# A change to a kernel

A Trainium2 kernel in raw Bass. Each change is traced through the code before it is run; then its result is given, and at the end why.

## The inputs

From the reference program:

~~~python
D_MODEL = 1024
BATCH = 1
SEQ = 256
DEPTH = 1
SSD_HEADS = 16
SSD_HEAD_DIM = 64
SSD_INNER = SSD_HEADS * SSD_HEAD_DIM
SSD_GROUPS = 2
SSD_STATE = 128
SSD_CONV = 4
SSD_CHUNK = 128
CONV_CH = SSD_INNER + 2 * SSD_GROUPS * SSD_STATE
SB_HEADS = 8
SB_HEAD_DIM = 64
SB_INNER = SB_HEADS * SB_HEAD_DIM
SB_BLOCK = 128
N_BRANCH = 2
MEM_LEN = 256
XA_HEADS = 4
XA_HEAD_DIM = 128
XA_INNER = XA_HEADS * XA_HEAD_DIM
N_EXPERTS = 32
TOP_K = 4
D_FF = D_MODEL
SWIGLU_LIMIT = 7.0
SWIGLU_ALPHA = 1.702
MOE_BLOCK = 256
EPS = 1e-6
SPLIT_Z = SSD_INNER
SPLIT_XBC = SPLIT_Z + CONV_CH
SPLIT_DT = SPLIT_XBC + SSD_HEADS
SPLIT_Q = SPLIT_DT + SB_INNER
SPLIT_K = SPLIT_Q + SB_INNER
SPLIT_V = SPLIT_K + SB_INNER
N_IN = SPLIT_V + N_BRANCH * D_MODEL
kernel_name = "hybrid_ssd_stickbreak_moe_block"
~~~

The reference program's inputs, by name, type and shape:

~~~text
x: float32 [1, 256, 1024]
mem: float32 [1, 256, 1024]
g_mix: float32 [1, 1024]
w_in: float32 [1, 1024, 6160]
conv_w: float32 [1, 4, 1536]
conv_b: float32 [1, 1536]
dt_bias: float32 [1, 16]
a_log: float32 [1, 16]
d_skip: float32 [1, 16]
g_ssd: float32 [1, 1024]
w_ssd_out: float32 [1, 1024, 1024]
w_sb_out: float32 [1, 512, 1024]
w_out: float32 [1, 1024, 1024]
g_xattn: float32 [1, 1024]
g_mem: float32 [1, 1024]
w_xq: float32 [1, 1024, 512]
w_xkv: float32 [1, 1024, 1024]
w_xo: float32 [1, 512, 1024]
g_moe: float32 [1, 1024]
w_router: float32 [1, 1024, 32]
b_router: float32 [1, 32]
w_gu: float32 [1, 32, 1024, 2048]
b_gu: float32 [1, 32, 2048]
w_down: float32 [1, 32, 1024, 1024]
b_down: float32 [1, 32, 1024]
g_final: float32 [1024]
~~~

## The kernel

This version passes the check below. Parts that the changes do not touch are left out, as marked.

~~~python
from contextlib import ExitStack
import numpy as np
import concourse.bass as bass
from concourse import mybir
F32 = mybir.dt.float32
F32R = mybir.dt.float32r
BF16 = mybir.dt.bfloat16
U32 = mybir.dt.uint32
I32 = mybir.dt.int32
ALU = mybir.AluOpType
ACT = mybir.ActivationFunctionType
AX = mybir.AxisListType
P = 128
D = 1024
T = 256
TB = T // P
KD = D // P
EPS = 1e-6
H_SSD, PD, NST, GRP = 16, 64, 128, 2
CONV = 4
NCB = (D + 2 * GRP * NST) // P
H_SB, DH = 8, 64
SB_IN = H_SB * DH
H_XA, DX = 4, 128
# ... lines 25 to 28 left out
COL_Q = COL_DT + H_SSD
# ... lines 30 to 33 left out
CH = 2048
# ... lines 35 to 74 left out
    before = EMPTIED[:EMPTIED.index(n) + 1]
# ... lines 76 to 80 left out
RING_SPLIT = RING - 2 * SPLIT - 1
# ... lines 82 to 130 left out
    return HALVED <= quad <= LAST_WHOLE
def pair_sem(m):
    return home(m) - home(m) % 2 if whole(m // 2) else home(m)
def pair_filled(m):
    if m == ONCE:
        return 16
    return 16 * sum(i != ONCE and pair_sem(i) == pair_sem(m) and not (whole(i // 2) and i % 2)
                    for i in range(m + 1 if not whole(m // 2) else m - m % 2 + 1))
# ... lines 139 to 147 stand in the diff
SQUARED = {"x": 1, "y": 5, "mem": 7, "h1": 8, "h2a": 9, "h2b": 10, "final0": 11, "final1": 12}
ROW_MIX, ROW_XATTN, ROW_MEM, ROW_SSD = 0, KD, 2 * KD, 3 * KD
ROW_CW = 4 * KD
# ... lines 151 to 157 stand in the diff
        def sb(name, shape, dt=F32):
            return ctx.enter_context(nc.sbuf_tensor(name, shape, dt))
        def sem(name):
            return ctx.enter_context(nc.semaphore(name))
        def aligned():
            return -(-nc.sbuf_base // 32) * 32
        aligned_of = {}
        ring_at = aligned()
# ... lines 166 to 170 left out
        once = nc.alloc_sbuf_tensor_at("once", [P, 2, CH], F32, offset=h_at)
        xT_hi = nc.alloc_sbuf_tensor_at("xT_hi", [P, KD, T], F32R, offset=ring_at + RING_SPLIT * CH * 4)
        xT_lo = nc.alloc_sbuf_tensor_at("xT_lo", [P, KD, T], F32R, offset=nT_at)
        w_parts = nc.alloc_sbuf_tensor_at("w_parts", [P, SPLIT, 2, CH], F32R, offset=ring_at + HALF_SLOT * CH * 4)
# ... lines 175 to 181 left out
        aligned_of["qT"] = aligned()
        qT = sb("qT", [P, H_SB // 2, T])
        spare_quad = nc.alloc_sbuf_tensor_at("spare_quad", [P, 4, CH], F32, offset=spare_at)
        aligned_of["xs"] = aligned()
# ... lines 186 to 190 left out
        gates_at = aligned()
# ... lines 192 to 194 left out
        kv_quad = nc.alloc_sbuf_tensor_at("kv_quad", [P, 4, CH], F32, offset=kv_at)
        aligned_of["scr"] = aligned()
        scr = sb("scr", [P, 4, 512])
        aligned_of["junk"] = aligned()
        junk_t = sb("junk", [P, 2 * TB * TABW])
        pcol = sb("pcol", [P, ROWS])
# ... lines 201 to 210 left out
        head_rows = sb("head_rows", [P, 3, H_SSD])
# ... lines 212 to 220 left out
        rsm = sb("rsm", [P, 8])
        xas = sb("xas", [P, 3, 2 * H_XA])
        mask = sb("mask", [P, TB, NE], BF16)
        ones_b = sb("ones_b", [P, P], BF16)
        strict_b = sb("strict_b", [P, P], BF16)
        gate_d = sb("gate_d", [P, TB, NE])
        gateT = sb("gateT", [2 * NE, TB, P])
        cnt_f = sb("cnt_f", [P, 1])
        cnt_i = sb("cnt_i", [P, 1], I32)
        w_dt = nc.alloc_sbuf_tensor_at("w_dt", [P, KD, H_SSD], F32, offset=aligned_of["xs"])
        w_dt_hi, w_dt_lo = (nc.alloc_sbuf_tensor_at(f"w_dt_{part}", [P, KD, H_SSD], F32R,
                                                    offset=aligned_of["junk"] + i * KD * H_SSD * 4)
                            for i, part in enumerate(("hi", "lo")))
        mem_lo = nc.alloc_sbuf_tensor_at("mem_lo", [P, KD, T], F32R, offset=aligned_of["xs"])
        mem_hi = nc.alloc_sbuf_tensor_at("mem_hi", [P, KD, T], F32R, offset=kv_at)
        sb_hi = nc.alloc_sbuf_tensor_at("sb_hi", [P, SB_IN // P, T], F32R, offset=aligned_of["qT"])
        sb_lo = nc.alloc_sbuf_tensor_at("sb_lo", [P, SB_IN // P, T], F32R, offset=aligned_of["scr"])
        o_hi, o_lo = (nc.alloc_sbuf_tensor_at(f"o_{name}", [P, H_XA, T], F32R,
                                              offset=aligned_of["scr"] + i * H_XA * T * 4)
                      for i, name in enumerate(("hi", "lo")))
        kT = kv[:, 0:D].rearrange("p (c t) -> p c t", t=T)
        v = kv[:, D:].rearrange("p (b d) -> p b d", b=TB)
        scr2 = small[:, 0:1024].rearrange("p (a b) -> p a b", a=2)
# ... lines 244 to 246 left out
        junk = junk_t[:].bitcast(BF16)
        z = xbuf[:, 0:TB * D].rearrange("p (b d) -> p b d", b=TB)
        xw = xbuf[:, TB * D:TB * D + D]
        merged = z
        xdt = xn
        memx = xn
        xkT = xn[:, 0, :].rearrange("p (c t) -> p c t", t=T)
        xv = xn[:, 1, :].rearrange("p (b d) -> p b d", b=TB)
        dfac_hi, dfac_lo = (nc.alloc_sbuf_tensor_at(f"dfac_{part}", [P, 2, 512], F32R,
                                                    offset=gates_at + i * 2 * 512 * 4)
# ... lines 257 to 263 stand in the diff
        dtT = scr[0:H_SSD, 2, 0:T]
        gfac = scr2
        SBC = 3 * P
        xcf = xcT[:].rearrange("p c t -> p (c t)")
        sp = [xcf[:, 768 * i:768 * (i + 1)].rearrange("p (a b) -> p a b", a=2) for i in range(2)]
        wsb = [xcf[:, 768 * (2 + i):768 * (3 + i)].rearrange("p (a b) -> p a b", a=2) for i in range(2)]
        xqT = kT
        hn2 = xn
# ... lines 272 to 276 left out
        hn_hi = nc.alloc_sbuf_tensor_at("hn_hi", [P, TB, D], F32R, offset=h_at)
        hn_lo = nc.alloc_sbuf_tensor_at("hn_lo", [P, TB, D], F32R, offset=xn_at)
        back_hi, back_lo = (nc.alloc_sbuf_tensor_at(f"back_{part}", [P, TB, SW], F32R, offset=xbuf_at + i * TB * SW * 4)
                            for i, part in enumerate(("hi", "lo")))
        first_hot = nc.alloc_sbuf_tensor_at("first_hot", [P, TB, GE * SLOTS], F32R, offset=aligned_of["scr"] + 512 * 4)
# ... lines 282 to 295 left out
        onehot_r = nc.alloc_sbuf_tensor_at("onehot_r", [P, TB, GE, SLOTS], F32R, offset=aligned_of["scr"])
# ... lines 297 to 317 left out
        def quadrant(i):
            return slice(NE * i, NE * i + NE)
        ps = ctx.enter_context(nc.psum_tensor("ps", [P, 8, 512], F32))
        x_in, prm_in, dtw_in, mem_in, late_in, moe_in = map(
            sem, ("x_in", "prm_in", "dtw_in", "mem_in", "late_in", "moe_in"))
        fin_done, fin_out = sem("fin_done"), sem("fin_out")
        slot_full = [sem(f"slot_full{i}") for i in range(RING_SPLIT)]
        pair_full = [sem(f"pair_full{i}") for i in range(PAIRS)]
        over_full = [sem(f"over_full{i}") for i in range(OLD_PAIRS)]
        chunk_used = sem("chunk_used")
        consts = sem("consts")
        sq_done = sem("sq_done")
        rstd, mean_sq = sem("rstd"), sem("mean_sq")
        hi_ready, xhi_ready, xlo_ready = sem("hi_ready"), sem("xhi_ready"), sem("xlo_ready")
# ... lines 332 to 338 stand in the diff
        tap_out, conv_done, silu_done = sem("tap_out"), sem("conv_done"), sem("silu_done")
        stripe_out = {"act": sem("stripe_out_act"), "dve": sem("stripe_out_dve"), "conv": conv_done}
        dt_hi, dt_lo, dt_chan, dt_taken = map(sem, ("dt_hi", "dt_lo", "dt_chan", "dt_taken"))
        dt_proj, dt_raw, dt_log, a_ready, da_ready, d_lo_ready = map(
            sem, ("dt_proj", "dt_raw", "dt_log", "a_ready", "da_ready", "d_lo_ready"))
        cs_done, cs_exp, cb_done = map(sem, ("cs_done", "cs_exp", "cb_done"))
        xs_tr, xs_out, xdt_ready = sem("xs_tr"), sem("xs_out"), sem("xdt_ready")
        d_ready, seg_done, e_ready, g_ready, ydiag = map(
            sem, ("d_ready", "seg_done", "e_ready", "g_ready", "ydiag"))
        y_taken = sem("y_taken")
        xw_ready, st_done, st_out, yoff_done, yoff_taken = map(
            sem, ("xw_ready", "st_done", "st_out", "yoff_done", "yoff_taken"))
        silu_z, gate_sig, y_full = sem("silu_z"), sem("gate_sig"), sem("y_full")
        sb_lg, sb_log, sb_sp, sb_acc, sb_min, sb_w, sb_wm, sb_o, sb_out = map(
            sem, ("sb_lg", "sb_log", "sb_sp", "sb_acc", "sb_min", "sb_w", "sb_wm", "sb_o", "sb_out"))
        xa_lg, xa_max, xa_exp, xa_prob, xa_tr, xa_trout, xa_o, xa_oout, xa_olo = map(
            sem, ("xa_lg", "xa_max", "xa_exp", "xa_prob", "xa_tr", "xa_trout", "xa_o", "xa_oout", "xa_olo"))
        xq_half, xq_out, xa_trout_dve, xo_half, h2_added, h2_act, h2_dve, deviation = map(
            sem, ("xq_half", "xq_out", "xa_trout_dve", "xo_half", "h2_added", "h2_act", "h2_dve", "deviation"))
        rt_done, rt_max, rt_exp, rt_mask, rk_done, rk_ready, gt_out = map(
            sem, ("rt_done", "rt_max", "rt_exp", "rt_mask", "rk_done", "rk_ready", "gt_out"))
        hot_ready, gathered, gather_out = sem("hot_ready"), sem("gathered"), sem("gather_out")
        gl_ready, gu_read, sg_ready, act_ready = map(
            sem, ("gl_ready", "gu_read", "sg_ready", "act_ready"))
        ht_done, ht_out, at_done, at_out, yb_ready, comb_done, y_done, yb_last, up_ready, \
            gatehot_made, sel_ready = map(
            sem, ("ht_done", "ht_out", "at_done", "at_out", "yb_ready", "comb_done", "y_done",
                  "yb_last", "up_ready", "gatehot_made",
                  "sel_ready"))
        hot_kept = sem("hot_kept")
        dve_step, act_step = sem("dve_step"), sem("act_step")
        out_sem, out_ready = sem("out_sem"), sem("out_ready")
        tail_full, seeded, once_in = sem("tail_full"), sem("seeded"), sem("once_in")
        rounded, hn_lo_ready = sem("rounded"), sem("hn_lo_ready")
        block = ctx.enter_context(nc.Block())
        def low_part(eng, ops, name, m, tiles=range(KT)):
            eng.wait_ge(slot_full[slot(m)], filled(m))
            for k in tiles:
                eng.wait_ge(hi_ready, hi_count(m, k))
                c = slice(k * SW, (k + 1) * SW)
                ops.tensor_tensor(w_lo[:, m % SPLIT, c], ring_slot(m)[:, c], w_hi[:, m % SPLIT, c],
                                  ALU.subtract).then_inc(lo_ready[name], 1)
# ... lines 381 to 384 left out
        def _(sp_):
# ... lines 386 to 404 left out
            def first_free(q):
# ... lines 406 to 411 left out
                    sp_.wait_ge(lo_ready[eng], count)
                    sp_.wait_ge(chunk_used, products_done(FIRST["xq"]))
                elif r == KV_QUAD and not late:
                    sp_.wait_ge(xa_lg, H_XA)
                    sp_.wait_ge(chunk_used, products_done(FIRST["xv"]))
                    sp_.wait_ge(xa_o, 2)
                elif r == KV_QUAD:
                    sp_.wait_ge(stripe_out["dve"], emptied(FIRST["sb_out"] + 2)[1])
# ... lines 420 to 430 stand in the diff
                        sp_.wait_ge(lo_ready[eng], count)
                if m == 0:
                    half = LO_HALF * SW
# ... lines 434 to 446 stand in the diff
                    sp_.dma_start(wr[:].rearrange("p (c k) n -> p c k n", k=4),
                                  w_router[0].rearrange("(c p k) n -> p c k n", p=P, k=4)).then_inc(late_in, 16)
                    sp_.dma_start(gmoe[:].rearrange("p (c k) -> p c k", k=4),
                                  g_moe[0].rearrange("(c p k) -> p c k", p=P, k=4)).then_inc(late_in, 16)
                    sp_.dma_start(brt[:], b_router[0].partition_broadcast(P)).then_inc(late_in, 16)
                if m == CHUNK_AT[(FIRST["gate"] + 3, 1)]:
                    sp_.wait_ge(ydiag, 8)
                    sp_.wait_ge(xw_ready, 1)
                    sp_.dma_start(memx[:], mem_rows).then_inc(mem_in, 16)
# ... lines 456 to 467 left out
            def pair_free(m):
                if m < dn_at(0, 0):
                    first_free(home(m))
                elif m == ONCE:
                    sp_.wait_ge(seeded, TB)
                    sp_.wait_ge(tr_done, 4 * TR_H2 + 4)
# ... lines 474 to 525 left out
        def _(pool):
# ... lines 527 to 536 left out
            nc.gpsimd.memset(ident[:], 0.0).then_inc(consts, 1)
            nc.gpsimd.memset(ones[:], 1.0).then_inc(consts, 1)
            nc.gpsimd.memset(nones, -1.0).then_inc(consts, 1)
            nc.gpsimd.memset(eps[:], EPS)
            nc.gpsimd.memset(mhalf[:], -0.5).then_inc(consts, 1)
            pool.wait_ge(consts, 4)
            nc.gpsimd.affine_select(out=ident[:], in_=ident[:], compare_op=ALU.not_equal, fill=1.0, base=0,
                                    pattern=[[-1, P]], channel_multiplier=1).then_inc(consts, 1)
            for dst, src, pat, cm, op in ((u_incl, ones, 1, -1, ALU.is_ge), (u_strict, ones, 1, -1, ALU.is_gt),
                                          (l_strict, ones, -1, 1, ALU.is_gt), (nl_incl, nones, -1, 1, ALU.is_ge)):
                nc.gpsimd.affine_select(out=dst[:], in_=src[:], compare_op=op, fill=0.0, base=0,
                                        pattern=[[pat, P]], channel_multiplier=cm).then_inc(consts, 1)
            nc.gpsimd.iota(iota_s[:], pattern=[[1, SLOTS]], base=1, channel_multiplier=0,
                           allow_small_or_imprecise_dtypes=True).then_inc(consts, 1)
            nc.gpsimd.iota(iota_e[:], pattern=[[1, NE]], base=0, channel_multiplier=0,
                           allow_small_or_imprecise_dtypes=True).then_inc(consts, 1)
            low_part(pool, nc.gpsimd, "pool", 0, tiles=range(LO_HALF, KT))
            for m in range(LO_DVE, 9):
                low_part(pool, nc.gpsimd, "pool", m)
            for i in range(4):
                one = ident[quadrant(i), quadrant(i)]
                if i:
                    pool.wait_ge(consts, 5 + 4 + 2 + 2 * i)
                nc.gpsimd.tensor_copy(identx[quadrant(i), 0:NPASS * NE].rearrange("p (a e) -> p a e", e=NE),
                                      one.unsqueeze(1).broadcast_to([NE, NPASS, NE])).then_inc(consts, 1)
                pool.wait_ge(consts, 5 + 4 + 2 + 2 * i + 1)
                nc.gpsimd.tensor_copy(identx[quadrant(i), NPASS * NE:], one[:, 0:TABW - NPASS * NE]).then_inc(consts, 1)
            pool.wait_ge(consts, 5 + 4 + 2 + 4 * 2)
            nc.gpsimd.tensor_copy(ones_b[:], ones[:]).then_inc(consts, 1)
            nc.gpsimd.tensor_copy(strict_b[:], u_strict[:]).then_inc(consts, 1)
            pool.wait_ge(late_in, 48)
            nc.gpsimd.tensor_tensor(wr[:], wr[:], gmoe[:].unsqueeze(2).broadcast_to([P, KD, NE]),
                                    ALU.mult).then_inc(consts, 1)
# ... lines 570 to 584 left out
            nc.gpsimd.tensor_tensor(back_lo[:], hn2[:, :, SW:], back_hi[:], ALU.subtract).then_inc(hn_lo_ready, 1)
            pool.wait_ge(rounded, 3)
            nc.gpsimd.tensor_tensor(hn_lo[:], hn2[:], hn_hi[:], ALU.subtract).then_inc(hn_lo_ready, 1)
# ... lines 588 to 591 left out
        def _(pe):
            mm = nc.tensor.matmul
            xT, memT2, sbT2, oT2 = (xT_hi, xT_lo), (mem_hi, mem_lo), (sb_hi, sb_lo), (o_hi, o_lo)
            def stripe(n, src, parts=(0, 1), tr=None, tiles=None, blocks=range(TB)):
# ... lines 596 to 602 left out
                for c in parts if kt > 4 else (0,):
                    if tr is not None and c:
                        pe.wait_ge(xlo_ready, XLO[tr][1])
                    if layout == "channel":
                        channel_products(n, src, c, b0, tiles)
                    else:
                        token_products(n, src, c, b0, tiles, blocks)
# ... lines 610 to 615 left out
            def channel_products(n, src, c, b0, tiles):
# ... lines 617 to 620 left out
                for cb in range(4):
                    if n == FIRST["xq"] and c == 1 and cb == 2:
                        i.then_inc(xq_half, 1)
                    for k in range(4):
                        if cb == 0:
                            if tiles is not None:
                                pe.wait_ge(tiles, 4 * c + k + 1)
# ... lines 628 to 631 left out
                                   start=(c == 0 and k == 0 and q == 0 and cb % 2 == 0),
                                   stop=(c == 1 and k == 3 and q == len(passes) - 1), skip_group_check=True)
                i.then_inc(chunk_used, 1)
            def first_products(c, b0, passes):
                m = CHUNK_AT[(0, c)]
                for q in (0, 2, 1):
                    w, a = passes[q]
                    for k in range(4):
# ... lines 640 to 646 stand in the diff
                            low_tile(m, k)
                        for cb in range(4):
                            i = mm(ps[:, b0 + cb // 2, (cb % 2) * T:(cb % 2 + 1) * T],
                                   w[:, k, cb * P:(cb + 1) * P], a[:, t, :],
                                   start=(t == 0 and q == 0 and cb % 2 == 0), stop=(t == KD - 1 and q == 1),
                                   skip_group_check=True)
                i.then_inc(chunk_used, 1)
            def head_products(n, b, passes):
# ... lines 655 to 667 left out
            def token_products(n, src, c, b0, tiles, blocks=range(TB), middle=None):
                passes = pairs(CHUNK_AT[(n, c)], src)
                for b in blocks:
# ... lines 671 to 673 left out
                    for k in range(4):
                        if middle is not None and k == 3:
                            middle()
                        if b == 0:
                            if tiles is not None:
                                pe.wait_ge(tiles, 4 * c + k + 1)
# ... lines 680 to 688 left out
            def transposes(n, src):
                for half in range(2):
                    for b in range(TB):
# ... lines 692 to 696 left out
                        i.then_inc(tr_done, 1)
            def pair_transposes(src, quarters):
                for j in quarters:
                    for k in (2 * j, 2 * j + 1):
                        for b in range(TB):
                            i = nc.tensor.transpose(ps[:, K_BANK[j], k % 2 * T + b * P:k % 2 * T + (b + 1) * P],
                                                    src[:, b, k * P:(k + 1) * P], ident[:])
                    i.then_inc(tr_done, 1)
            def ones_products(times, bank=2):
                for _ in range(times):
                    mm(ps[:, bank, 0:P], ones[:], ones[:], start=True, stop=True)
            def scale_row():
                pe.wait_ge(consts, 5)
                pe.wait_ge(rstd, 1)
                for b in range(TB):
                    i = mm(ps[:, 5, b * P:(b + 1) * P], ss[:, b:b + 1].broadcast_to([P, P]), ident[:],
                           start=True, stop=True)
# ... lines 714 to 720 stand in the diff
            stripe(2, xT)
            pe.wait_ge(consts, 9)
            pe.wait_ge(dt_hi, 1)
            pe.wait_ge(dt_lo, 1)
            for k in range(KD):
                for q, (w, a) in enumerate(((w_dt_hi, xT_hi), (w_dt_lo, xT_hi), (w_dt_hi, xT_lo))):
                    i = mm(ps[0:H_SSD, 4, 0:T], w[:, k, :], a[:, k, :], start=(k == 0 and q == 0),
                           stop=(k == KD - 1 and q == 2))
# ... lines 729 to 731 left out
            for b in range(TB):
                i = nc.tensor.transpose(ps[:, 4, b * H_SSD:(b + 1) * H_SSD], dtT[:, b * P:(b + 1) * P],
                                        ident[0:H_SSD, 0:H_SSD])
# ... lines 735 to 811 left out
            def sb_logits(i):
# ... lines 813 to 819 left out
                for e in range(2):
                    r = slice(64 * e, 64 * e + 64)
                    mm(ps[:, b0 + e, 0:T], kT[r, i, 0:P], qT[r, i, :], start=True, stop=False,
                       skip_group_check=True)
                    j = mm(ps[:, b0 + e, T:SBC], kT[r, i, P:T], qT[r, i, P:T], start=False, stop=False,
# ... lines 825 to 848 left out
            first, second = range(1), range(1, TB)
# ... lines 850 to 852 left out
            stripe(FIRST["gate"] + 1, xT, parts=(1,), blocks=first)
# ... lines 854 to 856 left out
            stripe(FIRST["gate"] + 2, xT, parts=(0,), blocks=first)
# ... lines 858 to 863 left out
            stripe(FIRST["gate"] + 3, xT, parts=(0,), blocks=first)
# ... lines 865 to 867 left out
            stripe(FIRST["gate"] + 3, xT, parts=(1,), blocks=first)
            sb_values(2)
            sb_values(3)
            pe.wait_ge(normed, NORMED[TR_Y])
            pe.wait_ge(sb_min, 4)
            pair_transposes(xs, (0, 1))
            stripe(FIRST["gate"] + 3, xT, parts=(1,), blocks=second)
            pe.wait_ge(sb_out, 4)
            pair_transposes(xs, (2, 3))
            stripe(FIRST["ssd_out"], xT, tiles=y_lo)
            pe.wait_ge(y_lo, KD)
            pe.wait_ge(normed, NORMED[TR_MEM])
            pair_transposes(memx, (0, 1, 2, 3))
# ... lines 881 to 883 left out
            stripe(FIRST["xk"], memT2, parts=(0,), tiles=m_lo)
            pe.wait_ge(m_lo, KD)
            transposes(TR_MERGED, merged)
            stripe(FIRST["xk"], memT2, parts=(1,), tiles=m_lo)
            stripe(FIRST["out"], xT, tr=TR_MERGED)
            stripe(FIRST["out"] + 1, xT, parts=(0,), tr=TR_MERGED)
            pe.wait_ge(stripe_out["dve"], emptied(FIRST["out"])[1])
            pair_transposes(h, (0, 1))
            stripe(FIRST["out"] + 1, xT, parts=(1,), tr=TR_MERGED)
            stripe(FIRST["xv"], memT2, parts=(0,))
            pe.wait_ge(stripe_out["dve"], emptied(FIRST["out"] + 1)[1])
            pair_transposes(h, (2, 3))
            stripe(FIRST["xq"], xT, tiles=h_lo)
# ... lines 897 to 926 left out
            def h_transposes(half, b, bank):
                for k in range(4):
                    i = nc.tensor.transpose(ps[:, bank, k * P:(k + 1) * P], pair_rows(h)[:, b, half, k, :], ident[:])
                i.then_inc(tr_done, 1)
# ... lines 931 to 943 left out
            pe.wait_ge(consts, N_CONST + 3)
# ... lines 945 to 959 left out
            ones_products(WARM[1], 4)
            pe.wait_ge(consts, N_CONST + 2)
# ... lines 962 to 968 left out
            def gather(k0):
                for k in range(2):
                    c = slice((k0 + k) * P, (k0 + k + 1) * P)
# ... lines 972 to 986 left out
            def back_gather(k0):
# ... lines 988 to 991 left out
                for k in range(2):
                    c = slice((k0 - 4 + k) * P, (k0 - 3 + k) * P)
# ... lines 994 to 1008 left out
            def combine(done=comb_done, each=False, hot=hotT):
                for b in range(TB):
                    if b and each:
                        i.then_inc(done, 1)
                    for half in range(2):
                        r = slice(64 * half, 64 * half + 64)
# ... lines 1015 to 1021 left out
            def final_gain(half):
                for c in range(4):
                    g = pcol[:, ROW_FIN + 4 * half + c:ROW_FIN + 4 * half + c + 1].broadcast_to([P, P])
# ... lines 1025 to 1071 left out
            def turn_act():
                for c in range(8):
                    for half in range(2):
                        r = slice(64 * half, 64 * half + 64)
# ... lines 1076 to 1197 left out
        def _(act):
# ... lines 1199 to 1205 left out
            def squares(src, c0):
# ... lines 1207 to 1209 left out
                af(junk[:, 0:src.shape[1]], src, ACT.Square, accum_out=ss[:, c0:c0 + 1]).then_inc(sq_done, 1)
            split = [0]
            def splits_to(last):
                for m in range(split[0], min(last + 1, FRONT_CH)):
# ... lines 1214 to 1216 left out
                    af(w_hi[:, m % SPLIT, :], ring_slot(m), ACT.Copy).then_inc(hi_ready, 1)
                    split[0] = m + 1
            def empty(n, func=ACT.Copy, scale=1.0, ahead=True):
# ... lines 1220 to 1233 left out
                if name in ("v", "z", "gate"):
                    act.wait_ge(rstd, 1)
                    for b in range(TB):
                        ins = af(dst[:, b], src[:, b], func, scale=ss[:, b:b + 1])
                    return ins.then_inc(stripe_out["act"], 1)
                return af(dst, src, func, scale=scale).then_inc(stripe_out["act"], 1)
            def root(c0, cols):
                act.wait_ge(sq_done, sq[0])
                s = ss[:, c0:c0 + cols]
                af(s, s, ACT.Sqrt, bias=eps[:], scale=1.0 / D).then_inc(deviation, 1)
            act.wait_ge(consts, 4)
            step(af(rsm[:, 0:1], eps[:], ACT.Sqrt, bias=eps[:], scale=1.0 / D))
            def first_high(tiles):
                act.wait_ge(*((first_in, 16) if tiles[0] < LO_HALF else (slot_full[slot(0)], filled(0))))
                for k in tiles:
                    c = slice(k * SW, (k + 1) * SW)
                    af(w_hi[:, 0, c], ring_slot(0)[:, c], ACT.Copy).then_inc(hi_ready, 1)
                split[0] = 1
            def high_tiles(tr, hi, gain, quarters, ready):
                for j in quarters:
                    act.wait_ge(tr_done, 4 * tr + j + 1)
# ... lines 1255 to 1272 stand in the diff
            for n in range(3):
                splits_to(products_done(n) + SPLIT - 2)
                act.wait_ge(chunk_used, products_done(n))
                splits_to(products_done(n) + SPLIT - 1)
                act.wait_ge(x_scaled, n + 1)
                for cb in range(4):
                    c = 4 * n + cb
# ... lines 1280 to 1294 stand in the diff
                af(xcT[:, 4 * n:4 * n + 4, :], xcT[:, 4 * n:4 * n + 4, :], ACT.Silu).then_inc(silu_done, 1)
            splits_to(products_done(FIRST["k"]) + SPLIT - 1)
            act.wait_ge(cs_done, 1)
            af(dt4[:, 6:8].rearrange("p a b h -> p (a b h)"), ps[:, 4, 32:96], ACT.Exp).then_inc(cs_exp, 1)
            def xs_copy(half):
                act.wait_ge(xs_tr, half + 1)
                for b in range(TB):
                    af(xs[:, b, half * 512:(half + 1) * 512], ps[:, 6 + b, :], ACT.Copy).then_inc(xs_out, 1)
# ... lines 1303 to 1306 left out
            af(btok[:].rearrange("p g n -> p (g n)"), ps[:, 4, 0:GRP * NST], ACT.Copy).then_inc(xs_out, 1)
            act.wait_ge(consts, 9)
            act.wait_ge(da_ready, 2)
            def low_factor(j):
# ... lines 1311 to 1313 left out
                for i4 in range(4):
                    af(dfac_lo[:, j % 2, i4 * P:(i4 + 1) * P], u_incl, ACT.Copy,
                       scale=dt4[:, 1, b, 4 * q + i4:4 * q + i4 + 1]).then_inc(d_lo_ready, 1)
# ... lines 1317 to 1341 left out
            af(s0, ps[:, 6:8, :], ACT.Copy).then_inc(st_out, 1)
            splits_to(19)
            empty(FIRST["gate"])
            def sb_softplus(pair):
# ... lines 1346 to 1355 left out
                for i in pair:
                    af(sp[i % 2], sp[i % 2], ACT.Exp, scale=-1.0).then_inc(act_step, 1)
# ... lines 1358 to 1384 left out
            high_tiles(TR_Y, xT_hi, pcol[:, ROW_SSD:ROW_SSD + KD], (0, 1), y_hi)
            high_tiles(TR_Y, xT_hi, pcol[:, ROW_SSD:ROW_SSD + KD], (2, 3), y_hi)
# ... lines 1387 to 1391 left out
            high_tiles(TR_MEM, mem_hi, pcol[:, ROW_MEM:ROW_MEM + KD], (0, 1, 2, 3), m_hi)
            splits_to(32)
            for half in range(2):
                for b in range(TB):
                    act.wait_ge(tr_done, 4 * TR_MERGED + 2 * half + b + 1)
                    af(xT_hi[:, 4 * half:4 * half + 4, b * P:(b + 1) * P],
                       ps[:, 4 + 2 * b + half, :].rearrange("p (k t) -> p k t", k=4),
                       ACT.Copy).then_inc(xhi_ready, 1)
            empty(FIRST["xk"])
            splits_to(37)
            g_xattn_k = pcol[:, ROW_XATTN:ROW_XATTN + KD]
            high_tiles(TR_H1, xT_hi, g_xattn_k, (0, 1), h_hi)
# ... lines 1404 to 1406 left out
            high_tiles(TR_H1, xT_hi, g_xattn_k, (2, 3), h_hi)
# ... lines 1408 to 1411 left out
            af(xqT[:, 0:2, :], ps[:, 2 * (n % 2), :].rearrange("p (c t) -> p c t", t=T), ACT.Copy,
               scale=DX ** -0.5).then_inc(xq_out, 1)
            act.wait_ge(chunk_used, products_done(n))
            af(xqT[:, 2:4, :], ps[:, 2 * (n % 2) + 1, :].rearrange("p (c t) -> p c t", t=T), ACT.Copy,
               scale=DX ** -0.5).then_inc(stripe_out["act"], 1)
            for hd in range(H_XA):
                act.wait_ge(xa_max, hd + 1)
                for b in range(TB):
                    u = 2 * hd + b
                    af(prob[:, u, :], ps[:, 4 + hd, b * T:(b + 1) * T], ACT.Exp, bias=xas[:, 0, u:u + 1],
                       scale=ss[:, 8 + b:9 + b], accum_out=xas[:, 1, u:u + 1]).then_inc(xa_exp, 1)
            empty(FIRST["xv"])
            for hd in range(2, H_XA):
                act.wait_ge(xa_tr, hd + 1)
                af(probT[:, hd].rearrange("p m t -> p (m t)"), ps[:, 4 + hd, :], ACT.Copy).then_inc(xa_trout, 1)
            for i in range(2):
                act.wait_ge(xa_o, i + 1)
                af(o_hi[:, 2 * i:2 * i + 2, :].rearrange("p h t -> p (h t)"), ps[:, 4 + i, :],
                   ACT.Copy).then_inc(xa_oout, 1)
            def h2_copy(half, b, bank, nth):
                act.wait_ge(tr_done, 4 * TR_H2 + nth)
                af(nT[:, 4 * half:4 * half + 4, b * P:(b + 1) * P], ps[:, bank, :].rearrange("p (k t) -> p k t", k=4),
                   ACT.Copy).then_inc(h2_act, 1)
            def norm_block(b):
                act.wait_ge(rstd, 5 + b)
                af(paired(hn2)[:, b], pair_rows(h)[:, b], ACT.Copy, scale=ss[:, 10 + b:11 + b]).then_inc(normed_act, 1)
# ... lines 1438 to 1446 left out
            for b in range(TB):
                af(ps[:, 2 * b:2 * b + 2, :].rearrange("p a d -> p (a d)"), h[:, b], ACT.Copy).then_inc(seeded, 1)
            act.wait_ge(normed_act, 2)
            af(back_hi[:], hn2[:, :, SW:], ACT.Copy).then_inc(rounded, 1)
            act.wait_ge(hot_ready, 1)
            af(first_hot[:], onehot.rearrange("p b e s -> p b (e s)"), ACT.Copy).then_inc(rounded, 1)
# ... lines 1453 to 1456 left out
            def gate(n):
                act.wait_ge(gl_ready, n + 1)
                af(sg, gl, ACT.Sigmoid, scale=ALPHA).then_inc(sg_ready, 1)
            def take_hot(n, dst=hotT, bank=6):
                act.wait_ge(ht_done, n + 1)
                af(dst.rearrange("p b t -> p (b t)"), ps[:, bank, 0:2 * P], ACT.Copy).then_inc(ht_out, 1)
            def take_act(n, dst=actT):
                act.wait_ge(at_done, n + 1)
                af(dst.rearrange("p c s -> p (c s)"), ps[:, 7, :], ACT.Copy).then_inc(at_out, 1)
            def take_gain(i):
                act.wait_ge(fin_done, i + 1)
                half = slice(i % 2 * SW, (i % 2 + 1) * SW)
                af(gfin[:, half], ps[:, 7, :], ACT.Copy).then_inc(fin_out, 1)
            for n in range(NE):
# ... lines 1471 to 1473 left out
                if n == 2:
                    act.wait_ge(chunk_used, FRONT_CH + ONCE + 1)
                    act.wait_ge(gathered, GE)
                    af(hn_hi[:], hn2[:], ACT.Copy).then_inc(rounded, 1)
                if n == TURNED_IN:
                    act.wait_ge(rk_done, 3)
                    af(gateT[:].rearrange("p b t -> p (b t)"), ps[0:2 * NE, 6, 0:T], ACT.Copy).then_inc(gt_out, 1)
# ... lines 1481 to 1486 left out
            with act.If(overflow_cond(act)):
                act.wait_ge(comb_done, NE - 1)
                act.wait_ge(ht_out, NE)
                af(hotT, hotT_last, ACT.Copy).then_inc(hot_kept, 1)
# ... lines 1491 to 1499 left out
                af(hotT_last, hotT, ACT.Copy).then_inc(hot_kept, 1)
# ... lines 1501 to 1506 left out
        def _(dve):
# ... lines 1508 to 1513 left out
            def squares(dst, src, c0):
                V.tensor_tensor_reduce(out=dst[:, 1, :], in0=src[:, 1, :], in1=src[:, 1, :], scale=1.0, scalar=0.0,
# ... lines 1516 to 1519 left out
                    V.tensor_scalar(dst[:, b], src[:, b], ss[:, c0 + b:c0 + b + 1], None,
                                    ALU.mult).then_inc(normed, 1)
            g_mix_k = pcol[:, ROW_MIX:ROW_MIX + KD]
            def low_tiles(lo, hi, gain, quarters, high, ready, first=0):
                for j in quarters:
                    dve.wait_ge(high, 2 * (j - first) + 2)
                    for k in (2 * j, 2 * j + 1):
# ... lines 1527 to 1547 stand in the diff
            squares(xn, h, 0)
            dve.wait_ge(deviation, 1)
            V.reciprocal(ss[:, 0:2], ss[:, 0:2]).then_inc(rstd, 1)
            dve.wait_ge(row_done, 1)
            step(V.tensor_copy(x_scale[:], ps[:, 5, 0:T]))
            x_row = x_scale[:].unsqueeze(1).broadcast_to([P, 4, T])
            def channel_stripe(n):
                dve.wait_ge(chunk_used, products_done(n))
# ... lines 1556 to 1559 left out
            def convolve(c):
                n, cb = c // 4, c % 4
                raw = ps[:, 2 * (n % 2) + cb // 2, (cb % 2) * T:(cb % 2 + 1) * T]
                for tap in range(3):
# ... lines 1564 to 1566 left out
                    i = V.scalar_tensor_tensor(out=xcT[:, c, back:], in0=raw[:, 0:T - back],
                                               scalar=pcol[:, ROW_CW + tap * NCB + c:ROW_CW + tap * NCB + c + 1],
                                               in1=xcT[:, c, back:], op0=ALU.mult, op1=ALU.add)
                    if tap < 2:
                        step(i)
                    else:
                        i.then_inc(conv_done, 1)
            for c in range(NCB):
# ... lines 1575 to 1585 stand in the diff
                i = V.scalar_tensor_tensor(out=dt4[:, 0, b], in0=ps[:, 4, b * H_SSD:(b + 1) * H_SSD],
                                           scalar=ss[:, b:b + 1], in1=head_rows[:, 0, :], op0=ALU.mult, op1=ALU.add)
            i.then_inc(dt_raw, 1)
            dve.wait_ge(dt_raw, 1)
            V.scalar_tensor_tensor(out=dt4[:, 1], in0=dt4[:, 0], scalar=-1.0, in1=dt4[:, 0],
                                   op0=ALU.mult, op1=ALU.max).then_inc(dt_raw, 1)
            V.scalar_tensor_tensor(out=qT[:], in0=channel_stripe(FIRST["q"]), scalar=DH ** -0.5, in1=x_row,
                                   op0=ALU.mult, op1=ALU.mult).then_inc(stripe_out["dve"], 1)
# ... lines 1594 to 1601 left out
            dve.wait_ge(consts, 9)
            step(V.tensor_copy(strict_r[:], l_strict))
            V.tensor_tensor(dt4[:, 1], dt4[:, 5], da_hi[:], ALU.subtract).then_inc(da_ready, 1)
# ... lines 1605 to 1621 left out
            dve.wait_ge(consts, 9)
# ... lines 1623 to 1629 left out
            def heads(t, width=PD):
                return t.unsqueeze(2).broadcast_to([P, H_SSD, width])
# ... lines 1632 to 1697 left out
            def sb_take(i):
                dve.wait_ge(sb_o, i + 1)
                step(V.tensor_copy(sb_hi[:, i, :], ps[:, 4 + 2 * (i % 2), 0:T]))
                V.tensor_tensor(sb_lo[:, i, :], ps[:, 4 + 2 * (i % 2), 0:T], sb_hi[:, i, :],
                                ALU.subtract).then_inc(sb_out, 1)
# ... lines 1703 to 1727 left out
            g_ssd_k = pcol[:, ROW_SSD:ROW_SSD + KD]
            low_tiles(xT_lo, xT_hi, g_ssd_k, (0, 1), y_hi, y_lo)
            dve.wait_ge(rstd, 3)
            normalise(memx, memx, 2, blocks=(0, 1))
            low_tiles(xT_lo, xT_hi, g_ssd_k, (2, 3), y_hi, y_lo)
            dve.wait_ge(gate_sig, 2)
            for n in range(2):
                c = slice(n * SW, (n + 1) * SW)
# ... lines 1736 to 1745 left out
                if n == 0:
                    low_tiles(mem_lo, mem_hi, pcol[:, ROW_MEM:ROW_MEM + KD], (0, 1, 2, 3), m_hi, m_lo)
            for half in range(2):
                for b in range(TB):
                    dve.wait_ge(xhi_ready, 2 * half + b + 1)
                    k, t = slice(4 * half, 4 * half + 4), slice(b * P, (b + 1) * P)
                    V.tensor_tensor(xT_lo[:, k, t], ps[:, 4 + 2 * b + half, :].rearrange("p (k t) -> p k t", k=4),
                                    xT_hi[:, k, t], ALU.subtract).then_inc(xlo_ready, 1)
# ... lines 1754 to 1759 left out
            g_xattn_k = pcol[:, ROW_XATTN:ROW_XATTN + KD]
            add_stripe("out", 0)
            low_tiles(xT_lo, xT_hi, g_xattn_k, (0, 1), h_hi, h_lo)
# ... lines 1763 to 1765 left out
            low_tiles(xT_lo, xT_hi, g_xattn_k, (2, 3), h_hi, h_lo)
            dve.wait_ge(rstd, 4)
            for hd in range(H_XA):
                dve.wait_ge(xa_lg, hd + 1)
                u = slice(2 * hd, 2 * hd + 2)
# ... lines 1771 to 1773 left out
            for hd in range(H_XA):
                dve.wait_ge(xa_exp, 2 * hd + 2)
                u = slice(2 * hd, 2 * hd + 2)
# ... lines 1777 to 1782 left out
            for i in range(2):
                dve.wait_ge(xa_oout, i + 1)
                V.tensor_tensor(o_lo[:, 2 * i:2 * i + 2, :].rearrange("p h t -> p (h t)"), ps[:, 4 + i, :],
                                o_hi[:, 2 * i:2 * i + 2, :].rearrange("p h t -> p (h t)"),
                                ALU.subtract).then_inc(xa_olo, 1)
# ... lines 1788 to 1792 left out
            def h2_copy(half, b, bank, nth):
                dve.wait_ge(tr_done, 4 * TR_H2 + nth)
# ... lines 1795 to 1805 left out
            dve.wait_ge(consts, N_CONST)
# ... lines 1807 to 1853 left out
            for p_ in range(NPASS):
                c = slice(p_ * NE, (p_ + 1) * NE)
# ... lines 1856 to 1929 left out
                        overflow_experts(p_ * NIT + g)
                dve.wait_ge(chunk_used, FRONT_CH + NPASS * NE * EXP_PR)
                dve.wait_ge(comb_done, NPASS * NE - 1)
                dve.wait_ge(fin_out, 4)
            take_down(FRONT_CH + NE * EXP_PR, NE - 1).then_inc(yb_last, 1)
            whole = [ps[:, 2 * b:2 * b + 2, :].rearrange("p a d -> p (a d)") for b in range(TB)]
            dve.wait_ge(fin_out, 2)
            for b in range(TB):
# ... lines 1938 to 1951 stand in the diff
    a["w_step"] = by_partition(np.asarray(inputs["w_in"])[0, :, COL_DT:COL_Q])
    chunks = []
    for n, c in CHUNKS:
        _, mat, col, _, _, _ = STRIPES[n]
        chunks.append(by_partition(np.asarray(inputs[mat])[0, c * 4 * P:(c + 1) * 4 * P, col:col + SW]).reshape(P, CH))
    a["chunks"] = np.stack(chunks)
    a["chunks"][0] = chunks[0].reshape(P, 2, CH // 2).transpose(1, 0, 2).reshape(P, CH)
    return a
def kernel(**inputs):
    import concourse.bacc as bacc
    from concourse.bass_utils import run_bass_kernel_spmd
    inputs = laid_out(inputs)
    nc = bacc.Bacc("TRN2", target_bir_lowering=False, num_devices=1, dynamic_dma_scratch_size=1024)
    arrays, args = {}, []
    for name in _INS:
        a = np.ascontiguousarray(inputs[name])
# ... lines 1968 to 1970 left out
    build(nc, *args)
    r = run_bass_kernel_spmd(nc, [arrays], core_ids=[0])
    return r.results[0]["out_h"]
~~~

## The check

Each version is built for the chip and then run in the instruction-level simulator with its race detector on. The run must end, and the outputs must be finite and agree with the reference within bounds. A version can fail by a data race, a semaphore race, a deadlock, NaN or inf, wrong values, a read of memory that it has not written, or a refusal by the build. The simulator fills memory that was never written with NaN and refuses most reads of bytes that still belong to an earlier tile.

## Change 1, to the kernel above

~~~diff
--- before.py
+++ after.py
@@ -139,9 +139,9 @@
 def last_user(m):
     return max(i for i in range(m - m % 2 if whole(m // 2) else m)
                if i != ONCE and (home(i) == home(m) or whole(m // 2) and home(i) // 2 == home(m) // 2))
-TR_Y, TR_MEM, TR_MERGED, TR_H1, TR_H2 = range(5)
-NORMED = [2, 4]
-WARM = (20, 4)
+TR_X, TR_Y, TR_MEM, TR_MERGED, TR_H1, TR_H2 = range(6)
+NORMED = [0, 2, 4]
+WARM = (14, 4)
 XLO = {TR_MERGED: (2, 4)}
 K_BANK = (5, 7, 4, 6)
 H2_BANKS = (4, 5)
@@ -151,7 +151,7 @@
 ROW_CB = ROW_CW + CONV * NCB
 ROW_FIN = ROW_CB + NCB
 ROWS = ROW_FIN + KD
-def build(nc, x_rows, x_turned, columns, mem_rows, chunks, w_step, dt_bias, a_log, d_skip, g_moe, w_router, b_router,
+def build(nc, x_rows, columns, mem_rows, chunks, w_step, dt_bias, a_log, d_skip, g_moe, w_router, b_router,
           w_gu, b_gu, w_down, b_down, out):
     ctx = ExitStack()
     with ctx:
@@ -257,7 +257,6 @@
                             for i, part in enumerate(("hi", "lo")))
         da_hi = nc.alloc_sbuf_tensor_at("da_hi", [P, TB, H_SSD], F32R, offset=small_at + 1792 * 4)
         strict_r = nc.alloc_sbuf_tensor_at("strict_r", [P, P], F32R, offset=gates_at + 4 * 512 * 4)
-        x_raw = nc.alloc_sbuf_tensor_at("x_raw", [P, KD, T], F32, offset=gates_at)
         x_scale = nc.alloc_sbuf_tensor_at("x_scale", [P, T], F32, offset=gates_at + 3 * 2 * 512 * 4)
         efac = scr[:, 2:4, :]
         s0 = scr[:, 0:2, :]
@@ -332,7 +331,7 @@
         lo_ready = {"dve": sem("lo_ready_dve"), "pool": sem("lo_ready_pool")}
         normed, normed_act, sq_dve = sem("normed"), sem("normed_act"), sem("sq_dve")
         tr_done = sem("tr_done")
-        xr_in = [sem(f"xr_in{i}") for i in range(2)]
+        step_in = sem("step_in")
         first_in, row_done, x_scaled = map(sem, ("first_in", "row_done", "x_scaled"))
         x_hi, x_hi_dve, x_lo, y_hi, y_lo, m_hi, m_lo, h_hi, h_lo = map(
             sem, ("x_hi", "x_hi_dve", "x_lo", "y_hi", "y_lo", "m_hi", "m_lo", "h_hi", "h_lo"))
@@ -420,11 +419,8 @@
                 elif r != SPARE_QUAD:
                     sp_.wait_ge(chunk_used, next(m for m in range(FRONT_CH - SPLIT, FRONT_CH)
                                                  if 2 * r + late == halves_pair(m)) + 1)
-            def fetch_x(half):
-                k = slice(4 * half, 4 * half + 4)
-                sp_.dma_start(x_raw[:, k, :], x_turned[half]).then_inc(xr_in[half], 16)
+            sp_.dma_start(h[:], x_rows).then_inc(x_in, 16)
             sp_.dma_start(pcol[:], columns).then_inc(prm_in, 16)
-            fetch_x(0)
             for m, (n, c) in enumerate(CHUNKS):
                 if m >= RING_SPLIT:
                     for eng, count in lo_counts(m - RING_SPLIT).items():
@@ -434,13 +430,11 @@
                     halves = chunks[m].rearrange("(a q) (s n) -> a (q s) n", a=2, s=2)
                     sp_.dma_start(ring_slot(m)[:, 0:half], halves[0]).then_inc(first_in, 16)
                     sp_.dma_start(ring_slot(m)[:, half:], halves[1]).then_inc(slot_full[slot(m)], 16)
-                    fetch_x(1)
                 else:
                     sp_.dma_start(ring_slot(m), chunks[m]).then_inc(slot_full[slot(m)], 16)
-                if m == 2:
-                    sp_.dma_start(h[:], x_rows).then_inc(x_in, 16)
+                if m == 1:
+                    sp_.dma_start(w_dt[:], w_step).then_inc(step_in, 16)
                 if m == RING_SPLIT - 1:
-                    sp_.dma_start(w_dt[:], w_step).then_inc(dtw_in, 16)
                     for i, vec in enumerate((dt_bias, a_log, d_skip)):
                         sp_.dma_start(head_rows[:, i, :], vec[0].partition_broadcast(P)).then_inc(dtw_in, 16)
                 if m == RING_SPLIT + 1:
@@ -640,7 +634,7 @@
                         t = 4 * c + k
                         if q == 0:
                             pe.wait_ge(hi_ready, hi_count(m, k))
-                            pe.wait_ge(x_hi_dve if t < 2 else x_hi, t + 1 if t < 2 else t - 1)
+                            pe.wait_ge(x_hi_dve if t < 4 else x_hi, t + 1 if t < 4 else t - 3)
                         elif q == 2:
                             pe.wait_ge(x_lo, t + 1)
                         else:
@@ -714,7 +708,9 @@
                 i.then_inc(row_done, 1)
             pe.wait_ge(consts, 2)
             ones_products(WARM[0])
-            pe.wait_ge(prm_in, 16)
+            pe.wait_ge(consts, 5)
+            pe.wait_ge(x_in, 16)
+            pair_transposes(h, (0, 1, 2, 3))
             stripe(0, xT)
             scale_row()
             stripe(1, xT)
@@ -1255,18 +1251,14 @@
                     for k in (2 * j, 2 * j + 1):
                         af(hi[:, k, :], ps[:, K_BANK[j], k % 2 * T:(k % 2 + 1) * T], ACT.Copy,
                            scale=gain[:, k:k + 1]).then_inc(ready, 1)
-            def x_high(tiles):
-                act.wait_ge(xr_in[tiles[0] // 4], 16)
-                for k in tiles:
-                    af(xT_hi[:, k, :], x_raw[:, k, :], ACT.Copy,
-                       scale=pcol[:, ROW_MIX + k:ROW_MIX + k + 1]).then_inc(x_hi, 1)
             act.wait_ge(prm_in, 16)
-            x_high((2, 3))
+            g_mix_k = pcol[:, ROW_MIX:ROW_MIX + KD]
             first_high((0, 1))
             first_high((2, 3))
-            x_high((4, 5, 6, 7))
+            high_tiles(TR_X, xT_hi, g_mix_k, (2, 3), x_hi)
+            act.wait_ge(step_in, 16)
+            af(w_dt_hi[:], w_dt[:], ACT.Copy).then_inc(dt_hi, 1)
             splits_to(2)
-            act.wait_ge(x_in, 16)
             squares(h[:, 0, :], 0)
             act.wait_ge(sq_dve, 1)
             root(0, 2)
@@ -1280,15 +1272,13 @@
                     src = ps[:, 2 * (n % 2) + cb // 2, (cb % 2) * T:(cb % 2 + 1) * T]
                     af(xcT[:, c, :], src, ACT.Identity, bias=pcol[:, ROW_CB + c:ROW_CB + c + 1],
                        scale=pcol[:, ROW_CW + 3 * NCB + c:ROW_CW + 3 * NCB + c + 1]).then_inc(tap_out, 1)
-                if n == 1:
-                    act.wait_ge(dtw_in, 64)
-                    af(w_dt_hi[:], w_dt[:], ACT.Copy).then_inc(dt_hi, 1)
             act.wait_ge(dt_chan, 1)
             af(dtT, ps[0:H_SSD, 4, 0:T], ACT.Copy).then_inc(dt_taken, 1)
             splits_to(CHUNK_AT[(FIRST["v"], 0)])
             act.wait_ge(dt_raw, 2)
             step(af(dt4[:, 2], dt4[:, 1], ACT.Exp, scale=-1.0))
             af(dt4[:, 3], dt4[:, 2], ACT.Ln, bias=1.0).then_inc(dt_log, 1)
+            act.wait_ge(dtw_in, 48)
             af(head_rows[:, 1, :], head_rows[:, 1, :], ACT.Exp).then_inc(a_ready, 1)
             for n in range(3):
                 act.wait_ge(conv_done, 4 * n + 4)
@@ -1527,21 +1517,17 @@
                         V.scalar_tensor_tensor(out=lo[:, k, :], in0=ps[:, K_BANK[j], k % 2 * T:(k % 2 + 1) * T],
                                                scalar=gain[:, k:k + 1], in1=hi[:, k, :], op0=ALU.mult,
                                                op1=ALU.subtract).then_inc(ready, 1)
-            def x_low(tiles, high, first):
-                for k in tiles:
-                    dve.wait_ge(high, k - first + 1)
-                    V.scalar_tensor_tensor(out=xT_lo[:, k, :], in0=x_raw[:, k, :], scalar=g_mix_k[:, k:k + 1],
-                                           in1=xT_hi[:, k, :], op0=ALU.mult, op1=ALU.subtract).then_inc(x_lo, 1)
             dve.wait_ge(prm_in, 16)
-            dve.wait_ge(xr_in[0], 16)
-            for k in range(2):
-                V.tensor_scalar(xT_hi[:, k, :], x_raw[:, k, :], g_mix_k[:, k:k + 1], None,
-                                ALU.mult).then_inc(x_hi_dve, 1)
-            x_low((0, 1), x_hi_dve, 0)
-            x_low((2, 3), x_hi, 2)
+            for j in range(2):
+                dve.wait_ge(tr_done, 4 * TR_X + j + 1)
+                for k in (2 * j, 2 * j + 1):
+                    V.tensor_scalar(xT_hi[:, k, :], ps[:, K_BANK[j], k % 2 * T:(k % 2 + 1) * T], g_mix_k[:, k:k + 1],
+                                    None, ALU.mult).then_inc(x_hi_dve, 1)
+            low_tiles(xT_lo, xT_hi, g_mix_k, (0, 1), x_hi_dve, x_lo)
             low_part(dve, V, "dve", 0, tiles=range(LO_HALF))
-            dve.wait_ge(xr_in[1], 16)
-            x_low((4, 5, 6, 7), x_hi, 2)
+            low_tiles(xT_lo, xT_hi, g_mix_k, (2, 3), x_hi, x_lo, first=2)
+            dve.wait_ge(dt_hi, 1)
+            V.tensor_tensor(w_dt_lo[:], w_dt[:], w_dt_hi[:], ALU.subtract).then_inc(dt_lo, 1)
             for m in range(1, LO_DVE):
                 low_part(dve, V, "dve", m)
             dve.wait_ge(x_in, 16)
@@ -1575,11 +1561,8 @@
                 if c % 4 == 0:
                     scale_stripe(c // 4)
                 convolve(c)
-                if c == 7:
-                    dve.wait_ge(dt_hi, 1)
-                    V.tensor_tensor(w_dt_lo[:], w_dt[:], w_dt_hi[:], ALU.subtract).then_inc(dt_lo, 1)
             dve.wait_ge(dt_proj, 1)
-            dve.wait_ge(dtw_in, 64)
+            dve.wait_ge(dtw_in, 48)
             def per_head(i):
                 return head_rows[:, i, :].unsqueeze(1).broadcast_to([P, TB, H_SSD])
             for b in range(TB):
@@ -1938,14 +1921,13 @@
                 dve.wait_ge(rstd, 7 + b)
                 V.scalar_tensor_tensor(out=xn[:, b, :], in0=whole[b], scalar=ss[:, 12 + b:13 + b], in1=gfin,
                                        op0=ALU.mult, op1=ALU.mult).then_inc(out_ready, 1)
-_INS = ["x_rows", "x_turned", "columns", "mem_rows", "chunks", "w_step", "dt_bias", "a_log", "d_skip", "g_moe",
+_INS = ["x_rows", "columns", "mem_rows", "chunks", "w_step", "dt_bias", "a_log", "d_skip", "g_moe",
         "w_router", "b_router", "w_gu", "b_gu", "w_down", "b_down"]
 def laid_out(inputs):
     def by_partition(rows):
         return np.asarray(rows).reshape(-1, P, rows.shape[-1]).transpose(1, 0, 2)
     a = dict(inputs)
     a["x_rows"], a["mem_rows"] = by_partition(inputs["x"][0]), by_partition(inputs["mem"][0])
-    a["x_turned"] = by_partition(np.asarray(inputs["x"])[0].T).reshape(P, 2, KD // 2, T).transpose(1, 0, 2, 3)
     rows = [np.asarray(inputs[n]).reshape(-1, P) for n in ("g_mix", "g_xattn", "g_mem", "g_ssd", "conv_w", "conv_b",
                                                            "g_final")]
     a["columns"] = np.concatenate(rows).T
~~~

### Trace

1. Inventory, in the order of the diff.
- `TR_X` becomes transpose group 0 and the others shift by one; `NORMED` gains a leading 0; `WARM[0]` goes from 20 to 14.
- `build` loses `x_turned`; the SBUF view `x_raw` at `gates_at` goes.
- `xr_in[0..1]` go; `step_in` is new.
- Sync queue: `h` is loaded first on `x_in`, the `fetch_x` loads go, and `w_dt` is loaded after chunk 1 on `step_in` (was `dtw_in`).
- PE `first_products`: tiles 0..3 wait on `x_hi_dve`, tiles 4..7 on `x_hi`.
- PE: waits on `consts` 5 and `x_in` 16, then `pair_transposes(h, (0,1,2,3))` into banks 5, 7, 4, 6.
- ACT: `high_tiles(TR_X, ...)` for quarters 2, 3; `w_dt_hi` is now written before `splits_to(2)` and `squares`; the waits on `x_in` and on `dtw_in` 64 go, and a wait on `dtw_in` 48 appears before the Exp of `head_rows`.
- DVE: `xT_hi` tiles 0..3 come from PSUM, `low_tiles` runs twice, `w_dt_lo` moves ahead of `low_part` for chunk 1, and the later wait becomes 48.
- Host: `x_turned` is dropped from `_INS` and `laid_out`.

2. Transpose counts. `pair_transposes` increments `tr_done` once per quarter, so it stands at 4 after TR_X. `high_tiles` waits for `4 * tr + j + 1`: 3 and 4 for quarters 2 and 3. DVE waits for 1 and 2. TR_Y is now 1 and its first wait is 5, which needs one increment past the first four. TR_MERGED = 3 waits for 13 upward, after 4 + 4 + 4. `NORMED[TR_Y]` = `NORMED[1]` = 2 and `NORMED[TR_MEM]` = 4, the former values. The counts agree.

3. Tile counts. DVE gives `x_hi_dve` 1..4 for t = 0..3, and PE waits for t+1 = 1..4. ACT gives `x_hi` 1..4 for k = 4..7, and PE waits for t-3 = 1..4. `low_tiles` for (0,1) with `first=0` waits for 2 and 4; for (2,3) with `first=2` it waits for 2 and 4 on `x_hi`. `x_lo` reaches 8, and PE waits for t+1 up to 8. No count is unreachable.

4. Do two engines meet in one PSUM bank? DVE reads bank 5 after `tr_done` 1 while PE writes 7, then 4, then 6. ACT reads bank 4 after 3, and PE then writes 6. DVE takes bank 4 in `low_tiles` only after `x_hi` 2, when ACT has moved to 6, and takes 6 only after `x_hi` 4. `scale_row` rewrites bank 5 after stripe 0, whose q = 2 products waited for `x_lo` up to 8. The dt products write bank 4 after that too. The Trainium skill's PSUM page asks for guarding by bank and quadrant, and these waits provide it. The transposes write F32 `h` into an F32 bank, within 2 KiB each (512 columns).

5. First readers of `h` and `ident`. PE waits for `x_in` 16 before reading `h`. ACT's removed wait is replaced by `tr_done` 4, which PE reaches only after its own wait on `x_in`; DVE keeps `dve.wait_ge(x_in, 16)`. `ident` is the fifth increment of `consts`, and pool waits for 4 before producing it. Both reads have a named writer.

6. `dtw_in` now receives three DMAs, 3 * 16 = 48, and both waits ask for 48. `w_dt` has its own `step_in` with one DMA and a wait of 16. No partial count can pass.

7. The new place of the `w_dt_hi` write. Its bytes come from `offset=aligned_of["junk"] + i * KD * H_SSD * 4`. KD * H_SSD * 4 = 8 * 16 * 4 = 512, so `w_dt_hi` is bytes 0..511 of the junk buffer and `w_dt_lo` is bytes 512..1023. `junk = junk_t[:].bitcast(BF16)` starts at that same base, since `aligned_of["junk"]` is taken immediately before `sb("junk", ...)`. Who else writes there early?

8. ACT's `squares` holds `af(junk[:, 0:src.shape[1]], src, ACT.Square, accum_out=...)`. Called as `squares(h[:, 0, :], 0)`, src is [128, 1024], so it writes 1024 BF16 elements: bytes 0..2047. Both halves of the dt weights lie inside. In the old order `squares` came first, and `w_dt_hi` was written only after stripe 1's taps (`if n == 1`), with `w_dt_lo` after `c == 7`. In the new order ACT runs `af(w_dt_hi[:], w_dt[:], ACT.Copy).then_inc(dt_hi, 1)`, then `splits_to(2)`, then `squares`.

9. Is the DVE use ordered against that square? DVE does `dve.wait_ge(dt_hi, 1)` and then `V.tensor_tensor(w_dt_lo[:], w_dt[:], w_dt_hi[:], ALU.subtract).then_inc(dt_lo, 1)`. It reads 0..511 and writes 512..1023. For safety ACT would need a wait on `dt_lo`, or DVE a wait on the square. The printed ACT lines after `dt_hi` show neither: `splits_to(2)` splits chunks 1 and 2, and the removed `x_in` wait would not have helped. The first `sq_dve` wait follows `squares`. On DVE, `low_tiles(..., (2, 3), x_hi, ...)` precedes the subtract, and ACT's `x_hi` increments precede its `w_dt_hi` write, so nothing there orders the square either. The waits in lines 1207 to 1209 and 1214 to 1216 are left out, and the finding rests on the printed ones.

10. What if an unseen wait did order them? The value would still be lost. PE reads `w_dt_hi` and `w_dt_lo` after stripe 2, hence after `scale_row`'s `rstd` wait. ACT's `root` follows `squares`, and DVE's reciprocal follows `deviation`, so the square lands before that read. With no later write of `w_dt_hi`, PE would multiply by pairs of BF16 squares taken as F32R words. If instead the square and the subtract run loose, `w_dt_lo` is either overwritten or computed from a mixture. Waiting on `dt_hi` and `dt_lo` shows only that the first writes happened.

11. Remaining places. `x_raw` has no printed reader left. `xT_hi` and `xT_lo` keep their addresses and now get their data from PSUM; a `tensor_scalar` and a `scalar_tensor_tensor` with one PSUM tensor input each are within the PSUM page's limit for VectorE. `g_mix_k` is defined on DVE and newly on ACT. The removed `prm_in` wait on PE protected no operand of the first stripes, since the gains are applied by ACT and DVE, which still wait.

12. Weighing. Transposes, counts and banks close. The moved dt split does not: ACT's Square writes bytes 0..2047 of junk while DVE reads 0..511 and writes 512..1023, with no printed edge between the two. Wrong dt weights would follow in any order, but the race detector should meet the unordered pair first. The forecast is a data race, with wrong values as the second possibility.

Verdict before the run: it fails with a data race (chance of passing: 5 in 100).

### Result

The version failed with a data race.

~~~text
RaceCondition: Single-core race (core 0)
WRITE(junk) without proper synchronization with prior op READ(w_dt_hi_56) which is DVE instruction #15, but this WRITE is only synchronized with DVE instructions through #0.
Prior Instruction I-8069 : DVE TensorTensor wait:S[dt_hi]>=1 out=[dt.float32r@w_dt_lo_57_set:[[128, 128], [1, 128]]] in=[dt.float32@w_dt_55_set:[[128, 128], [1, 128]], dt.float32r@w_dt_hi_56_set:[[128, 128], [1, 128]]] op=AluOpType.subtract  update:S[dt_lo]++1
Current Instruction I-7321 : ACT Activation out=[dt.bfloat16@junk_set:[[1056, 128], [1, 1024]], dt.float32@ss_set:[[16, 128], [1, 1]]] in=[dt.float32@h_set:[[2048, 128], [1, 1024]], 0, 1, 0] func=ActivationFunctionType.Square  update:S[sq_done]++1
~~~

## Trying a fix

Steps 7 to 9 already found it: the message's ACT `Square` I-7321 writes `junk`, 1024 BF16 elements, over the `w_dt_hi` that DVE `subtract` I-8069 reads. The repair restores the old order: square, its `sq_done`, then `w_dt_hi`, then `w_dt_lo`.

~~~diff
--- before.py
+++ after.py
@@ -1257,8 +1257,9 @@
             first_high((2, 3))
             high_tiles(TR_X, xT_hi, g_mix_k, (2, 3), x_hi)
-            act.wait_ge(step_in, 16)
-            af(w_dt_hi[:], w_dt[:], ACT.Copy).then_inc(dt_hi, 1)
             splits_to(2)
             squares(h[:, 0, :], 0)
+            act.wait_ge(step_in, 16)
+            act.wait_ge(sq_done, 1)
+            af(w_dt_hi[:], w_dt[:], ACT.Copy).then_inc(dt_hi, 1)
             act.wait_ge(sq_dve, 1)
             root(0, 2)
@@ -1527,8 +1528,8 @@
             low_part(dve, V, "dve", 0, tiles=range(LO_HALF))
             low_tiles(xT_lo, xT_hi, g_mix_k, (2, 3), x_hi, x_lo, first=2)
+            for m in range(1, LO_DVE):
+                low_part(dve, V, "dve", m)
             dve.wait_ge(dt_hi, 1)
             V.tensor_tensor(w_dt_lo[:], w_dt[:], w_dt_hi[:], ALU.subtract).then_inc(dt_lo, 1)
-            for m in range(1, LO_DVE):
-                low_part(dve, V, "dve", m)
             dve.wait_ge(x_in, 16)
             squares(xn, h, 0)
~~~

The wait on `sq_done` 1 orders the square before `w_dt_hi`, and `dt_hi` carries that order to the subtract, so both halves survive until PE reads them. ACT gives `dt_hi` before it waits for `sq_dve`, and DVE takes it before its own squares, so no cycle is visible. The count of 1 agrees with `SQUARED["x"]`. What remains is a hidden fault in the new transposes or a left-out wait, which looks less likely than a pass. Chance of passing: 84 in 100.

The patched version passed the check.

The run confirms that waiting for the Square before writing `w_dt_hi`, and so before the subtract, cures the fault in the simulator; the patched version was not run on a chip. It gives up only the early place of the dt split: it no longer comes before the Square on ACT or before the loop over `low_part` from chunk 1 on DVE. The DVE hunk was not tested alone, and the race did not need it. Separate bytes, such as those freed at `gates_at`, could keep the early split if left-out users allow it.

## Why change 1 failed

A write must be ordered after another engine's earlier read of the same bytes; the message states this rule. Before the change, `squares` came first on ACT and `w_dt_hi` was written after the taps of stripe 1, so `dt_hi` put the square before DVE's read.

A chip would be harmed too. The Trainium skill's architecture overview says that engines run in parallel and synchronize only through semaphores.

The trace in hindsight. The forecast was right and so was its cause. Steps 7 to 9 decided it.

Step 9's clause "For safety ACT would need a wait on `dt_lo`, or DVE a wait on the square" must not be read as a repair. Either wait would order this pair, but not keep `w_dt_hi`. With the second, DVE would subtract squares, and with either PE would still read an overwritten `w_dt_hi`, as step 10 shows.

Steps 9 and 10 touch left-out wait lines; the message's "only synchronized with DVE instructions through #0" settles that none orders the pair. The wrong values named in step 10 were not seen in a run. The pass of the patched version bears out the counts of steps 2, 3 and 6 in the simulator.

To carry over. When a change moves a write to bytes that tensors share, list every other reader and writer of those bytes by offset and length. Check that the write is ordered after the earlier uses, and that no other write on any engine can fall between it and its last reader.
